# A change to a kernel

A Trainium2 kernel in Tile. Each change is traced through the code before it is run; then its result is given, and at the end why.

## The inputs

From the reference program:

~~~python
D_MODEL = 1024
BATCH = 1
SEQ = 512
DEPTH = 2
RWKV_WIDTH = D_MODEL // 2
RWKV_HEAD_DIM = 64
RWKV_HEADS = RWKV_WIDTH // RWKV_HEAD_DIM
W_LORA = 64
A_LORA = 64
G_LORA = 128
RWKV_PROJ = 3 * RWKV_WIDTH + W_LORA + A_LORA + G_LORA
RWKV_NORM_EPS = 64e-5
POOL_WINDOWS = (2, 4, 8, 16)
POOL_GROUPS = len(POOL_WINDOWS)
POOL_WIDTH = D_MODEL // 2
POOL_GROUP_DIM = POOL_WIDTH // POOL_GROUPS
EVEN_PROJ = RWKV_PROJ + POOL_WIDTH
CONV_CHANNELS = D_MODEL // 2
CONV_WIDTH = 31
RET_WIDTH = D_MODEL // 2
RET_HEAD_DIM = 64
RET_HEADS = RET_WIDTH // RET_HEAD_DIM
RET_CHUNK = 128
ROPE_BASE = 10000.0
ODD_PROJ = 2 * CONV_CHANNELS + 4 * RET_WIDTH
MIX_WIDTH = D_MODEL
MOE_GROUPS = 4
EXPERTS_PER_GROUP = 8
N_EXPERTS = MOE_GROUPS * EXPERTS_PER_GROUP
TOP_K_IN_GROUP = 2
D_EXPERT = 128
ALPHA = (2.0 * DEPTH) ** 0.25
BETA = (8.0 * DEPTH) ** -0.25
LN_EPS = 1e-5
kernel_name = "hybrid_rwkv7_pool_conformer_retention_hmoe"
_first_inputs = setup_inputs
~~~

The reference program's inputs, by name, type and shape:

~~~text
x: float32 [1, 512, 1024]
ev_w_in: float32 [1, 1024, 2304]
ev_mu: float32 [1, 1792]
ev_w0: float32 [1, 512]
ev_w2: float32 [1, 64, 512]
ev_a0: float32 [1, 512]
ev_a2: float32 [1, 64, 512]
ev_g2: float32 [1, 128, 512]
ev_k_k: float32 [1, 512]
ev_k_a: float32 [1, 512]
ev_r_k: float32 [1, 8, 64]
ev_lnx_g: float32 [1, 512]
ev_lnx_b: float32 [1, 512]
ev_pool_w: float32 [1, 4, 128, 128]
ev_pool_scale: float32 [1, 512]
ev_w_out: float32 [1, 1024, 1024]
od_w_in: float32 [1, 1024, 3072]
od_conv_w: float32 [1, 31, 512]
od_conv_b: float32 [1, 512]
od_cln_g: float32 [1, 512]
od_cln_b: float32 [1, 512]
od_gn_g: float32 [1, 512]
od_gn_b: float32 [1, 512]
od_w_out: float32 [1, 1024, 1024]
ln_mix_g: float32 [2, 1024]
ln_mix_b: float32 [2, 1024]
rg_w: float32 [2, 1024, 4]
rg_b: float32 [2, 4]
re_w: float32 [2, 1024, 32]
re_b: float32 [2, 32]
e_w1: float32 [2, 32, 1024, 128]
e_w3: float32 [2, 32, 1024, 128]
e_w2: float32 [2, 32, 128, 1024]
ln_ffn_g: float32 [2, 1024]
ln_ffn_b: float32 [2, 1024]
~~~

## The kernel

This version passes the check below. Parts that the changes do not touch are left out, as marked.

~~~python
import math
from contextlib import ExitStack
import concourse.bass as bass
import concourse.tile as tile
from concourse import mybir
from concourse.masks import make_identity
from concourse._compat import with_exitstack
F32 = mybir.dt.float32
F32R = mybir.dt.float32r
BF16 = mybir.dt.bfloat16
I32 = mybir.dt.int32
AF = mybir.ActivationFunctionType
OP = mybir.AluOpType
AX = mybir.AxisListType
PSUM = bass.MemoryType.PSUM
DRAM = bass.MemoryType.DRAM
D = 1024
S = 512
NT = S // 128
KT = D // 128
ALPHA = 4.0 ** 0.25
LN_EPS = 1e-5
# ... lines 23 to 25 left out
class Flow:
# ... lines 27 to 32 left out
        self.done = set()
        self.columns, self.warm = {}, {0: False}
        self.pe, self.V, self.A, self.G, self.D = (
            Flow.Engine(self, n, e) for n, e in (("PE", nc.tensor), ("V", nc.vector), ("A", nc.scalar), ("G", nc.gpsimd),
                                                 ("D", nc.sync)))
# ... lines 38 to 69 left out
    def note(self, e, op, args, kw, r):
# ... lines 71 to 79 left out
        if k not in self.made:
            n, ring = self.enter(out.tensor)
            bufs = out.tensor.bufs or out.tensor.tag_meta.bufs
# ... lines 83 to 90 left out
        ready = t1 + (2.0 if d == "D" else 0.0)
# ... lines 92 to 97 left out
    def enter(self, tensor):
        ring = self.rings.setdefault(tensor.tag, [])
        if tensor.name not in self.place:
            self.place[tensor.name] = len(ring)
            ring.append(tensor.name)
        return self.place[tensor.name], ring
# ... lines 104 to 118 left out
    def at(self, v, e):
        t, s = self.made.get(v.tensor.name, (0.0, "D"))
# ... lines 121 to 123 left out
    def wait(self, *keys):
        while not set(keys) <= self.done:
            yield None
    def take(self, pool, shape, name, bufs):
        taken = self.rooms.setdefault(name, [])
        while len(taken) >= bufs and not taken[-bufs]:
            yield None
        t = pool.tile(shape, F32, name=name)
        self.enter(t.tensor)
        taken.append(False)
        self.version += 1
        return t, (taken, len(taken) - 1)
    def give(self, room):
        room[0][room[1]] = True
        self.version += 1
    def run(self, streams):
        state = [[g, None] for g in streams]
        for st in state:
            st[1] = next(st[0])
        while state:
            best, moved = None, False
            k, part = divmod(self.free["PE"], self.TICK)
            short = self.columns.get(k, 0.0) < self.enough * self.lead * part / self.TICK
            for st in sorted(state, key=lambda st: not (short and st[0].__name__ == "dense")):
                while st[1] is None:
                    n = len(self.done), self.version
                    try:
                        st[1] = next(st[0])
                    except StopIteration:
                        state.remove(st)
                        moved = True
                        break
                    if st[1] is None and n == (len(self.done), self.version):
                        break
                    moved = True
                if st[1] is None:
                    continue
                e, needs = st[1]
                t = max([self.free[e]] + [self.at(v, e) for v in needs])
                if best is None or t < best[0] - self.slack:
                    best = t, st
            if best is None:
                if not moved:
                    raise RuntimeError("every stream is blocked")
                continue
            st = best[1]
            self.cur = st[0].__name__
            try:
                st[1] = next(st[0])
            except StopIteration:
                state.remove(st)
def run_streams(main, fill, ratio):
    t, credit = 0.0, 0.0
    ready = {id(g): 0.0 for g in main + fill}
    main, fill = list(main), list(fill)
    def step(group, force):
        nonlocal t
        for g in list(group):
            while ready[id(g)] <= t or force:
# ... lines 183 to 190 left out
                ready[id(g)] = t + r[1]
                return r[0]
        return None
    while main or fill:
        order = ((main, 1), (fill, 0)) if credit <= 0 else ((fill, 0), (main, 1))
        for group, m in order:
# ... lines 197 to 200 left out
        else:
            later = [ready[id(g)] for g in main + fill if ready[id(g)] > t]
# ... lines 203 to 208 left out
class Kernel:
    def __init__(self, ctx, tc, a, out, dbg=None):
        self.ctx, self.tc, self.nc, self.a, self.out, self.dbg = ctx, tc, tc.nc, a, out, dbg or {}
# ... lines 212 to 217 left out
    def setup(self):
        nc, a = self.nc, self.a
        cp = self.ctx.enter_context(self.tc.tile_pool(name="cp", bufs=1))
        self.cp = cp
        self.ident = cp.tile([128, 128], F32, name="ident")
        make_identity(nc, self.ident)
        self.x = cp.tile([128, NT, D], F32, name="x")
        self.nhalf = cp.tile([128, 1], F32, name="nhalf")
        nc.vector.memset(self.nhalf, -0.5)
        self.ones = cp.tile([128, 1], F32, name="ones")
        nc.vector.memset(self.ones, 1.0)
# ... lines 229 to 234 stand in the diff
        return t
    def x_room(self):
        t = [self.xp.tile([128, 4, S], F32R, name=f"x{n}") for n in range(4)]
        return t[:2], t[2:]
    def split(self, hi, lo, src, eng=None):
        nc = self.nc
        nc.scalar.copy(hi, src)
        (eng or nc.vector).tensor_tensor(lo, src, hi.bitcast(F32), op=OP.subtract)
    def mixer0(self):
        nc, tc, a = self.nc, self.tc, self.a
        flow = self.flow = Flow(nc)
        V, G, A, PE = flow.V, flow.G, flow.A, flow.pe
        mm = PE.matmul
        H2 = (0, 64)
        ctx = ExitStack()
        with ctx:
            enter = ctx.enter_context
            sp = enter(tc.tile_pool(name="m0", bufs=1))
            wp = enter(tc.tile_pool(name="w0", bufs=2))
            rp = enter(tc.tile_pool(name="r0", bufs=1))
            dp = enter(tc.tile_pool(name="d0", bufs=2))
            zp = enter(tc.tile_pool(name="z0", bufs=1))
            pp = enter(tc.tile_pool(name="pp", bufs=2, space=PSUM))
            pm = enter(tc.tile_pool(name="pm", bufs=2, space=PSUM))
            pi = enter(tc.tile_pool(name="pi", bufs=2, space=PSUM))
            py = enter(tc.tile_pool(name="py", bufs=1, space=PSUM))
            if MANUAL:
                enter(tc.manual_schedule())
# ... lines 263 to 266 left out
            order = [12, 4, 0, 13, 8, 5, 1, 9, 14, 6, 2, 10, 15, 7, 3, 11, 16, 17]
            items = [(W, 0, KT, 128 * ti, 128) for ti in order]
            items += [(Wo, k, 2, 512 * h, 512) for k in (4, 6, 0) for h in range(2)] + [(Wo, k, 1, 0, D) for k in (2, 3)]
# ... lines 270 to 289 left out
            flow.made[self.x.tensor.name] = 2.5, "D"
            fetch(0)
            mu = self.cols(sp, a["ev_mu"][0], 14, "mu")
            w0 = self.cols(sp, a["ev_w0"][0], 4, "w0")
            a0 = self.cols(sp, a["ev_a0"][0], 4, "a0")
            kk = self.cols(sp, a["ev_k_k"][0], 4, "kk")
# ... lines 296 to 300 left out
            lg = sp.tile([128, 4, 128], F32, name="lg")
# ... lines 302 to 331 left out
            V.tensor_scalar(omu, mu, -1.0, 1.0, op0=OP.mult, op1=OP.add)
# ... lines 333 to 335 left out
            V.tensor_scalar(nkk, kk, -1.0, None, op0=OP.mult)
# ... lines 337 to 339 left out
            done, wait = flow.done, flow.wait
            c8 = lambda t: t.rearrange("p (c t) -> p c t", t=64)
            bank = lambda pool, shape, name: flow.take(pool, [128] + shape, name, 2)
            def weights():
                for n in range(len(items)):
                    if n >= 2:
                        yield from wait(("wdone", n - 2))
                    halved[n] = yield from halve(raws.pop(n), V, "V")
                    done.add(("w", n))
                    fetch(n + 2)
            units = []
            def unit(parts):
                n = len(units)
                if n >= 2:
                    yield from wait(("read", n - 2))
                ps = None
                for k, (lhs, rhs) in enumerate(parts):
                    yield "PE", (lhs[0], lhs[1], rhs[0], rhs[1])
                    if ps is None:
                        ps = pp.tile([128, S], F32, name="pp")
                        units.append(ps)
                    for i, j in ((0, 0), (0, 1), (1, 0)):
                        mm(ps, lhs[i], rhs[j], start=k == 0 and i + j == 0, stop=k == len(parts) - 1 and i == 1)
                done.add(("unit", n))
            def dense():
                n = 0
                for n, ti in enumerate(order):
                    yield from wait(("w", n))
# ... lines 368 to 374 stand in the diff
                        n += 1
                        yield from wait(("w", n), *keys)
                        wt = halved.pop(n)
                        for t in range(NT):
                            ts = slice(128 * t, 128 * t + 128)
                            yield from unit([([q[:, k0 + k, ts] if m is pT else q[k][:, ts] for q in m],
                                              [w[:, k, :] for w in wt]) for k in range(2)])
                        done.add(("wdone", n))
                yield from wait(("w", n + 1), ("w", n + 2), ("o", 2), ("o", 3))
                wts = [halved.pop(n + 1 + k) for k in range(2)]
                for t in range(NT):
                    ts = slice(128 * t, 128 * t + 128)
                    for h in range(2):
                        yield from unit([([q[2 + k][:, ts] for q in yT], [w[:, 0, 512 * h:512 * h + 512] for w in wts[k]])
                                         for k in range(2)])
            def evacuate():
                n = 0
                for n, ti in enumerate(order):
                    yield from wait(("unit", n))
                    ps = units[n]
                    i = ti % 4
                    if ti >= 14:
                        if ti > 14:
                            yield from wait(("pooled", ti - 15))
                        yield "A", (ps,)
                        u = zp.tile([128, 16 + S], F32, name="pu")
                        G.memset(u[:, :16], 0.0)
                        A.copy(u[:, 16:], ps)
                        z[ti] = u
                    else:
                        if ti < 12 and i:
                            yield from wait(("v", i - 1) if ti // 4 == 2 else ("prep", i - 1))
                        yield "A", (ps,)
                        t = (zp if ti < 12 else sp).tile([128, S], F32, name=("zr", "zk", "zv", f"z{ti}")[ti // 4])
                        A.activation(t, ps, AF.Identity, scale=omu[:, ti:ti + 1])
                        yield "V", (t,)
                        V.scalar_tensor_tensor(t[:, 1:], ps[:, :S - 1], mu[:, ti:ti + 1], t[:, 1:], op0=OP.mult, op1=OP.add)
                        if ti == 12:
                            yield "A", (t,)
                            A.activation(t[:64], t[:64], AF.Tanh)
                        if ti == 13:
                            yield "A", (t,)
                            A.activation(t, t, AF.Sigmoid)
                        z[ti] = t
                    done.add(("z", ti))
                    done.add(("read", n))
                for scale in (ALPHA, 1.0, 1.0, 1.0):
                    for q in range(2 * NT):
                        n += 1
                        yield from wait(("unit", n))
                        t, h = (q % NT, q // NT) if n < len(order) + 6 * NT else (q // 2, q % 2)
                        yield "V", (units[n],)
# ... lines 427 to 432 stand in the diff
                f(ps)
                yield e, (ps,)
                return ps, room
            def small(lhsT, rhs):
                return product((lhsT, rhs), [S], lambda ps: mm(ps, lhsT, rhs, start=True, stop=True), "A")
            def head_sums(src):
                def f(ps):
                    for c in range(4):
                        mm(ps[:, c], src[:, 128 * c:128 * c + 128], hsel, start=True, stop=True)
                return product((src,), [4, 2], f, "V")
            def prep():
                for i in range(4):
                    ci = slice(128 * i, 128 * i + 128)
                    yield from wait(("z", 12))
                    if i:
                        yield from wait(("side", i - 1), ("G", i - 1))
                    if i >= 2:
                        yield from wait(("in", i - 2), ("o", i - 2))
                    ps, room = yield from small(wa2[:64, ci], z[12][:64])
                    sg = zp.tile([128, S], F32, name="sg")
                    A.activation(sg, ps, AF.Sigmoid, bias=w0[:, i:i + 1])
                    flow.give(room)
# ... lines 455 to 459 left out
                    A.activation(av, ps, AF.Sigmoid, bias=a0[:, i:i + 1])
                    flow.give(room)
# ... lines 462 to 464 left out
                    A.activation(pe[:, :, 1:], c8(cum), AF.Exp, scale=-EM05)
                    yield "A", (cum,)
                    pn = zp.tile([128, S], F32, name="pn")
                    A.activation(pn, cum, AF.Exp, scale=EM05)
                    pcol = dp.tile([128, 8], F32, name="pcol")
# ... lines 470 to 475 left out
                    yield from wait(("z", 4 + i))
# ... lines 477 to 485 left out
                    yield from wait(("z", i))
# ... lines 487 to 510 left out
                    yield from wait(("z", 13))
# ... lines 512 to 535 left out
            def solve():
                for i in range(4):
                    yield from wait(("ab", i))
                    if i >= 2:
                        yield from wait(("y", i - 2))
                    d = pre[i]
                    ar, b8, n2 = d["ar"], c8(d["bt"]), d["n2"]
                    by = d["by"] = dp.tile([128, 2, 4, 2, 64], F32, name="by")
                    lt, T, Tt = [], [], []
# ... lines 545 to 561 left out
                    for g in range(2):
                        yield "V", (lt[g],)
                        Tt.append(rp.tile([128, 4, 64], F32, name=f"Tt{g}"))
                        T.append(rp.tile([128, 4, 64], F32, name=f"T{g}"))
# ... lines 566 to 592 left out
                    yield from wait(("side", i))
# ... lines 594 to 636 left out
            def side():
                for i in range(4):
                    yield from wait(("ab", i))
                    if i >= 2:
                        yield from wait(("y", i - 2), ("o", i - 2))
                    if i:
                        yield from wait(("in", i - 1))
                    d = pre[i]
                    ar, n2 = d["ar"], d["n2"]
                    def turned(src, e):
                        def f(ps):
                            for c in range(4):
                                PE.transpose(ps[:, c], src(c), self.ident)
# ... lines 650 to 657 left out
                    yield from wait(("G", i))
# ... lines 659 to 662 left out
                    yield from wait(("z", 8 + i))
# ... lines 664 to 668 left out
                    yield from wait(("prep", i))
# ... lines 670 to 683 left out
                    def f(ps):
                        for h in range(2):
                            within(ps[:, h], lambda c: lk[:, h, c], lambda c: vt[:, c, h])
# ... lines 687 to 697 left out
            def states():
                for i in range(4):
                    yield from wait(("in", i))
                    if i:
                        yield from wait(("norm", i - 1))
                    d = pre[i]
                    M, R, N, by, yv, vt, wu, pcol = (d[n] for n in ("M", "R", "N", "by", "yv", "vt", "wu", "pcol"))
                    psy = d["psy"] = py.tile([128, 2, 512], F32, name="py")
                    ph = [psy[:, h, :256].rearrange("p (c v) -> p c v", v=64) for h in range(2)]
                    Sa = rp.tile([128, 8, 64], F32, name="Sa")
                    yield "PE", (yv, vt)
                    for h in range(2):
                        for c in range(4):
                            for p in H2:
                                mm(ph[h][p:p + 64, c], yv[p:p + 64, h, c], vt[p:p + 64, c, h], start=not c, stop=False,
                                   skip_group_check=True)
                    for h in range(2):
                        yield "PE", (by, wu[h])
                        for c in range(4):
                            for p in H2:
                                mm(ph[h][p:p + 64, c], by[p:p + 64, h, c, 1], wu[h][p:p + 64, c, 1], start=False, stop=False,
                                   skip_group_check=True)
                    St = N[:, 0, 0]
                    for c in range(1, 8):
                        if c < 7:
                            ps, room = yield from bank(pm, [64], "pm")
                            yield "PE", (St,)
                            for h in H2:
                                mm(ps[h:h + 64], M[h:h + 64, c // 2, c % 2], St[h:h + 64], start=True, stop=True)
                            Sn = Sa[:, c + 1]
                            V.scalar_tensor_tensor(Sn, ps, pcol[:, c:c + 1], N[:, c // 2, c % 2], op0=OP.mult, op1=OP.add)
                            flow.give(room)
                        d["S", c] = St
                        St = Sn
                    for c in (1, 0, 2, 3):
                        yield "PE", (Sa,)
                        for s in range(2):
                            for h in range(2):
                                p = h ^ s
                                if c + p:
                                    i0, o0 = H2[h], H2[p]
                                    mm(ph[h][o0:o0 + 64, c], R[i0:i0 + 64, c, p], d["S", 2 * c + p][i0:i0 + 64], start=False,
                                       stop=c == 3, skip_group_check=True)
                    d["ph"] = psy[:, :, :256].rearrange("p h (c v) -> p h c v", v=64)
                    done.add(("y", i))
            def heads():
                for i in range(4):
                    yield from wait(("y", i), ("gv", i))
                    d = pre.pop(i)
                    ph, bv, gv = (d[n] for n in ("ph", "bv", "gv"))
                    st = rp.tile([128, 2, 4, 6], F32, name="bst")
                    mv = rp.tile([128, 2, 4, 2], F32, name="bmv")
# ... lines 750 to 757 left out
                    rs = rp.tile([128, 2, 4], F32, name="rs")
# ... lines 759 to 771 left out
                    def f(ps):
                        for c in range(4):
                            PE.transpose(ps[:, c], yf[:, c], self.ident)
# ... lines 775 to 777 left out
                    flow.give(room)
                    if i == 2:
                        yield from wait("x^T")
                        room = self.xp.tile([128, 2, 2, S], F32R, name="x0")
# ... lines 782 to 784 left out
                    A.copy(yT[0][i], yg)
                    e = "V" if i == 3 else "G"
                    yield e, (yT[0][i],)
                    (V if i == 3 else G).tensor_tensor(yT[1][i], yg, yT[0][i].bitcast(F32), op=OP.subtract)
                    done.add(("o", i))
            def pools():
                for g in range(4):
                    yield from wait(("z", 14 + g))
                    u = s = z[14 + g]
                    for b in range(g + 1):
                        yield "G", (s,)
                        s2 = zp.tile([128, 16 + S], F32, name=f"ps{b % 2}")
                        m = 1 << b
                        G.memset(s2[:, :16], 0.0)
                        G.tensor_tensor(s2[:, 16:], s[:, 16:], s[:, 16 - m:16 + S - m], op=OP.add)
                        s = s2
                    yield "V", (s,)
                    pl = zp.tile([128, S], F32, name="pl", tag=f"ps{(g + 1) % 2}")
                    V.scalar_tensor_tensor(pl, s[:, 16:], 1.0 / (2 << g), u[:, 16:], op0=OP.mult, op1=OP.subtract)
                    fx = zp.tile([128, 16], F32, name="fx")
                    V.tensor_tensor(fx, s[:, 16:32], invc[:, g, :], op=OP.mult)
                    V.tensor_tensor(pl[:, :16], fx, u[:, 16:32], op=OP.subtract)
                    ps, room = yield from small(pw[:, g, :], pl)
                    yp = zp.tile([128, S], F32, name="yp", tag="pu")
                    A.activation(yp, ps, AF.Copy, scale=psc[:, g:g + 1])
                    flow.give(room)
                    yield "A", (yp,)
                    A.copy(pT[0][:, g, :], yp)
                    yield "G", (pT[0],)
# ... lines 814 to 820 stand in the diff
        mm = nc.tensor.matmul
        ctx = ExitStack()
        with ctx:
            enter = ctx.enter_context
            wp = enter(tc.tile_pool(name="w1", bufs=2))
            bp = enter(tc.tile_pool(name="b1", bufs=2))
            sp = enter(tc.tile_pool(name="m1", bufs=1))
            pp = enter(tc.tile_pool(name="pp1", bufs=2, space=PSUM))
            ptp = enter(tc.tile_pool(name="pt1", bufs=2, space=PSUM))
            psc = enter(tc.tile_pool(name="ps1", bufs=2, space=PSUM))
            pre = enter(tc.tile_pool(name="pr1", bufs=1, space=PSUM))
            W, Wo = a["od_w_in"][0], a["od_w_out"][0]
            items = [(W, 0, KT, ((512 + 128 * i, 128), (128 * i, 128))) for i in range(4)]
            items += [(W, 0, KT, ((1024 + 256 * i, 256),)) for i in range(8)]
            items += [(Wo, r, 4, ((c, 512),)) for r in (0, 4) for c in (0, 512)]
            raws, halved = {}, {}
            def fetch(n):
                if n < len(items):
                    w, r, nk, cols = items[n]
                    raws[n] = wp.tile([128, nk, sum(m for _, m in cols)], F32, name="wr")
                    at = 0
                    for c, m in cols:
                        nc.sync.dma_start(raws[n][:, :, at:at + m],
                                          w[128 * r:128 * (r + nk), c:c + m].rearrange("(k p) c -> p k c", p=128))
                        at += m
            def split(n, eng=None):
                if n in raws:
                    raw = raws.pop(n)
                    hi = wp.tile(list(raw.shape), F32R, name="wh")
                    lo = wp.tile(list(raw.shape), F32R, name="wl")
                    self.split(hi, lo, raw, eng or G)
                    halved[n] = hi, lo
            def take(n):
                split(n, V)
                fetch(n + 2)
                return halved.pop(n)
# ... lines 857 to 873 left out
            ps = ptp.tile([128, 4, 31], F32, name="pt")
# ... lines 875 to 881 left out
                    ps = ptp.tile([128, 4, 128], F32, name="pt")
# ... lines 883 to 891 left out
            us, taps, done = {}, [], set()
            def wait(*keys):
                while not set(keys) <= done:
                    yield "blocked"
# ... lines 896 to 921 left out
            def projections():
# ... lines 923 to 969 left out
                for h in range(2):
                    wt = take(12 + h)
                    for t in range(NT):
                        if t == 1:
                            split(13 + h)
                        yield from wait(("mc", t))
                        yield from out_part(wt, [m[:, :, 128 * t:128 * t + 128] for m in mc], t, h, ALPHA)
                done.add("conv out")
            def out_part(wt, m, t, h, scale):
# ... lines 979 to 984 left out
                xs = x[:, t, 512 * h:512 * h + 512]
                V.scalar_tensor_tensor(xs, xs, scale, ps, op0=OP.mult, op1=OP.add)
            def conv_norm():
                yield from wait("conv", "x^T")
                mc.extend(self.xp.tile([128, 4, S], F32R, name=f"x{j}") for j in range(2))
                for t in range(NT):
                    ts = slice(128 * t, 128 * t + 128)
                    ps = ptp.tile([128, 512], F32, name="pt")
                    for i in range(4):
                        nc.tensor.transpose(ps[:, 128 * i:128 * i + 128], acc[:, i, ts], self.ident)
                    st = bp.tile([128, 6], F32, name="cst")
                    V.bn_stats(st, ps)
                    mv = bp.tile([128, 2], F32, name="cmv")
                    V.bn_aggr(mv, st)
                    rs = bp.tile([128, 1], F32, name="crs")
# ... lines 1000 to 1004 left out
                    ps = ptp.tile([128, 4, 128], F32, name="pt")
# ... lines 1006 to 1014 left out
            def retention():
                R = None
                dmh = dm.rearrange("p (i g) t -> p g i t", g=2)
                for n in range(NT):
                    yield from wait(("qkv", n))
                    if n > 1:
                        yield from wait(("norm", n - 2))
# ... lines 1022 to 1024 left out
                    ps = ptp.tile([128, 4, 128], F32, name="pt")
# ... lines 1026 to 1030 left out
                    ps = ptp.tile([128, 4, 128], F32, name="pt")
# ... lines 1032 to 1040 left out
                    pss = [psc.tile([128, 4, 128], F32, name="ps") for g in range(2)]
# ... lines 1042 to 1074 left out
                    st = bp.tile([128, 8, 6], F32, name="rst")
                    mv = bp.tile([128, 8, 2], F32, name="rmv")
# ... lines 1077 to 1080 left out
                    rs = bp.tile([128, 8], F32, name="rrs")
# ... lines 1082 to 1085 left out
                    for g in range(2):
                        V.tensor_tensor(r8[:, g::2], prs[g], mv[:, g::2, 0].unsqueeze(2).to_broadcast([128, 4, 64]),
                                        op=OP.subtract)
                    V.tensor_tensor(r8, r8, rs.unsqueeze(2).to_broadcast([128, 8, 64]), op=OP.mult)
                    done.add(("ret", n))
                    yield 0.9, 2.0
            def ret_norm():
                for n in range(NT):
                    yield from wait(("ret", n), "gr")
                    yield 0, 3.5
                    ts = slice(128 * n, 128 * n + 128)
                    ps = ptp.tile([128, 4, 128], F32, name="pt")
                    for i in range(4):
                        nc.tensor.transpose(ps[:, i], rn[n][:, 128 * i:128 * i + 128], self.ident)
                    done.add(("norm", n))
                    yr = bp.tile([128, 4, 128], F32, name="yc")
                    for i in range(4):
                        A.activation(yr[:, i], ps[:, i], AF.Identity, scale=gng[:, i:i + 1], bias=gnb[:, i:i + 1])
                    V.tensor_tensor(yr, yr, sgr[:, :, ts], op=OP.mult)
                    mr[n] = [bp.tile([128, 4, 128], F32R, name=f"mr{j}") for j in range(2)]
                    self.split(*mr[n], yr)
                    yield 0.85, 2.5
                    done.add(("mr", n))
            def ret_out():
                yield from wait("conv out")
                wt = [take(14), take(15)]
                for t in range(NT):
                    yield from wait(("mr", t))
                    for h in range(2):
                        yield from out_part(wt[h], mr[t], t, h, 1.0)
            run_streams([ret_norm(), conv_norm(), retention()], [projections(), ret_out()], 1.0)
    def moments(self, pool, x):
        nc = self.nc
        st = pool.tile([128, 2, 6], F32, name="lst")
        for h in range(2):
            nc.vector.bn_stats(st[:, h, :], x[:, 512 * h:512 * h + 512])
        mv = pool.tile([128, 2], F32, name="lmv")
        nc.vector.bn_aggr(mv, st.rearrange("p a b -> p (a b)"))
        rs = pool.tile([128, 1], F32, name="lrs")
# ... lines 1125 to 1137 stand in the diff
        mm = nc.tensor.matmul
        ctx = ExitStack()
        with ctx:
            enter = ctx.enter_context
# ... lines 1142 to 1218 stand in the diff
                xg.append(t_)
            def small(name, *shape, dt=F32):
                return sp.tile([128] + list(shape), dt, name=name)
            gl = lg[:, :, 0:4]
            el = lg[:, :, 4:36].rearrange("p t (g e) -> p t g e", g=4)
            def first_max(src, n, ir, tag):
                m = small("fm_m" + tag, NT)
                V.tensor_reduce(m, src, axis=AX.X, op=OP.max)
                v = small("fm_v" + tag, NT, n)
                V.tensor_tensor(v, src, m.unsqueeze(2).to_broadcast([128, NT, n]), op=OP.is_equal)
                V.tensor_tensor(v, v, ir.unsqueeze(1).to_broadcast([128, NT, n]), op=OP.mult)
# ... lines 1230 to 1232 left out
                V.tensor_tensor(oh, v, vm.unsqueeze(2).to_broadcast([128, NT, n]), op=OP.is_equal)
# ... lines 1234 to 1236 left out
            V.tensor_tensor(es, el, Go.unsqueeze(3).to_broadcast([128, NT, 4, 8]), op=OP.mult)
# ... lines 1238 to 1245 left out
            def spread(dst, o):
                V.tensor_tensor(dst.rearrange("p t (g e) -> p t g e", g=4), o.unsqueeze(2).to_broadcast([128, NT, 4, 8]),
                                Go.unsqueeze(3).to_broadcast([128, NT, 4, 8]), op=OP.mult)
# ... lines 1249 to 1251 left out
            for t in range(NT):
                for u in range(t):
                    mm(pp[:, t], trb[:, 128:], M[:, u], start=u == 0, stop=False)
                mm(pp[:, t], trb[:, :128], M[:, t], start=t == 0, stop=True)
# ... lines 1256 to 1299 left out
            def fetch(p, idx):
                G.indirect_dma_start(
                    out=xg[p % NG], out_offset=None, in_=xd,
                    in_offset=bass.IndirectOffsetOnAxis(ap=idx, axis=0),
# ... lines 1304 to 1307 left out
            V.tensor_tensor(ge, gl, gm.unsqueeze(2).to_broadcast([128, NT, 4]), op=OP.subtract)
# ... lines 1309 to 1311 left out
            V.tensor_tensor(m2, m2, m1, op=OP.subtract)
# ... lines 1313 to 1316 left out
            V.reciprocal(gates[:, 0], gates[:, 0])
            V.tensor_tensor(gates[:, 1], gates[:, 0], e21, op=OP.mult)
            gb = small("gb", 2, NT, dt=BF16)
            for w in range(2, 5):
                V.tensor_copy(gb, gates)
                V.tensor_copy(dig[:, :, :, w], gb)
                if w < 4:
                    V.tensor_tensor(gates, gates, gb, op=OP.subtract)
            for c in range(2):
                digits(c, 2, 5, E, ev)
            tg = py.tile([128, 3, 16], F32, name="ptg", tag="py")
# ... lines 1328 to 1333 stand in the diff
                    ps = pt.tile([128, 4, 128], F32, name="pt")
                    for k in range(4):
                        kk = 4 * g + k
                        nc.tensor.transpose(ps[:, k], xrows[:, 128 * kk:128 * kk + 128], self.ident)
                    for k in range(4):
                        kk = 4 * g + k
                        A.activation(xt[:, kk], ps[:, k], AF.Identity, scale=gc[:, kk:kk + 1], bias=bc[:, kk:kk + 1])
                return xt
            def hidden(xt, ws, gate):
                hp = ph.tile([128, 2, 128], F32, name="ph")
                for k in range(KT):
                    for j in range(2):
                        mm(hp[64 * j:64 * j + 64], xt[:, k, 64 * j:64 * j + 64], ws[j][0][:, k],
                           start=k == 0, stop=k == KT - 1)
                hs = bp.tile([128, 128], F32, name="hs")
# ... lines 1349 to 1351 left out
            def down(hs):
                ps = pt.tile([128, 128], F32, name="pth", tag="pt")
                nc.tensor.transpose(ps, hs, self.ident)
                hT = bp.tile([128, 128], F32, name="hT")
                A.copy(hT, ps)
                return hT
            def outputs(hT, ws):
                yh = bp.tile([128, D], F32R, name="yh", bufs=4)
                yl = bp.tile([128, D], F32R, name="yl", bufs=4)
                for half in range(2):
                    ps = py.tile([128, 512], F32, name="py")
                    h = slice(512 * half, 512 * half + 512)
                    for j in range(2):
                        mm(ps[64 * j:64 * j + 64], hT[:, 64 * j:64 * j + 64], ws[j][1][:, h], start=True, stop=True)
                    self.split(yh[:, h], yl[:, h], ps)
                return yh, yl
            def places(tok):
                P = bp.tile([128, S], F32R, name="P", bufs=4)
                V.tensor_scalar(P, it, tok, None, op0=OP.is_equal)
                return P
            def combine(parts, t, half, scale):
# ... lines 1373 to 1377 left out
                xs = x[:, t, 512 * half:512 * half + 512]
                V.scalar_tensor_tensor(xs, xs, scale, ps, op0=OP.mult, op1=OP.add)
            def overflow():
# ... lines 1381 to 1397 left out
                pi = small("pi", 2, NT, dt=I32)
# ... lines 1399 to 1438 left out
            xt = columns(xg[0])
            for p in range(16):
                ws, wq = wq[:2], wq[2:]
# ... lines 1442 to 1464 left out
                xt = nxt
            wq = [load_expert(block_expert(n)) for n in range(2)]
# ... lines 1467 to 1580 left out
~~~

## The check

Each version is built for the chip and then run in the instruction-level simulator with its race detector on. The run must end, and the outputs must be finite and agree with the reference within bounds. A version can fail by a data race, a semaphore race, a deadlock, NaN or inf, wrong values, a read of memory that it has not written, or a refusal by the build. The simulator fills memory that was never written with NaN and refuses most reads of bytes that still belong to an earlier tile. Tile gives a tile its slot at its first write; tiles of one tag take their slots in the order in which the code first writes them, while other ready work may be reordered; a deadlock over slots is found when the kernel is built.

## Change 1, to the kernel above

~~~diff
--- before.py
+++ after.py
@@ -229,6 +229,7 @@
         self.idc = cp.tile([128, 64], F32, name="idc")
         nc.sync.dma_start(self.idc, a["c_id64"])
         self.xp = self.ctx.enter_context(self.tc.tile_pool(name="xp", bufs=1))
+        self.dp = self.ctx.enter_context(self.tc.tile_pool(name="dp", bufs=1, space=DRAM))
     def cols(self, pool, ap, n, name):
         t = pool.tile([128, n], F32, name=name)
         self.nc.sync.dma_start(t, ap.rearrange("(n p) -> p n", p=128))
@@ -368,7 +369,7 @@
                     wt = halved.pop(n)
                     yield from unit([([w[:, k, :] for w in wt], [x[k // 4][:, k % 4, :] for x in xT]) for k in range(KT)])
                     done.add(("wdone", n))
-                done.add("x^T")
+                done.update(("x^T", "room"))
                 for m, k0 in ((pT, 0), (pT, 2), (yT, 0)):
                     keys = [("p" if m is pT else "o", k0 + k) for k in range(2)]
                     for h in range(2):
@@ -427,6 +428,8 @@
                         xs = self.x[:, t, 512 * h:512 * h + 512]
                         V.scalar_tensor_tensor(xs, xs, scale, units[n], op0=OP.mult, op1=OP.add)
                         done.add(("read", n))
+                        if n >= len(order) + 6 * NT and h:
+                            done.add(("x", t))
             def product(needs, shape, f, e):
                 ps, room = yield from bank(pm, shape, "pm")
                 yield "PE", needs
@@ -814,7 +817,13 @@
                     G.tensor_tensor(pT[1][:, g, :], yp, pT[0][:, g, :].bitcast(F32), op=OP.subtract)
                     done.add(("pooled", g))
                     done.add(("p", g))
-            flow.run([states(), heads(), solve(), evacuate(), side(), prep(), weights(), dense(), pools()])
+            def room(pool, name):
+                def take(shape):
+                    t, r = yield from bank(pool, shape, name)
+                    return t, lambda: flow.give(r)
+                return take
+            begin = self.start(0, flow, rp, room(pi, "pi"), room(pm, "pm"))
+            flow.run([states(), heads(), solve(), evacuate(), *begin, side(), prep(), weights(), dense(), pools()])
     def mixer1(self):
         nc, tc, a, x = self.nc, self.tc, self.a, self.x
         V, G, A = nc.vector, nc.gpsimd, nc.scalar
@@ -1125,13 +1134,119 @@
         nc.vector.tensor_scalar(rs, mv[:, 1:2], LN_EPS, None, op0=OP.add)
         nc.gpsimd.tensor_tensor(rs, rs, self.nhalf, op=OP.pow)
         return mv[:, 0:1], rs
-    def normalise(self, pool, x):
-        mu, rs = self.moments(pool, x)
-        self.nc.vector.tensor_scalar(x, x, mu, rs, op0=OP.subtract, op1=OP.mult)
     def layer_norm(self, pool, x, g, b):
         mu, rs = self.moments(pool, x)
         self.nc.vector.scalar_tensor_tensor(x, x, mu, g, op0=OP.subtract, op1=OP.mult)
         self.nc.vector.scalar_tensor_tensor(x, x, rs, b, op0=OP.mult, op1=OP.add)
+    def load_expert(self, L, e, tiles, dma):
+        w13, w2 = tiles
+        if isinstance(e, int):
+            w1_, w3_, w2_ = (self.a[n][L, e] for n in ("e_w1", "e_w3", "e_w2"))
+        else:
+            w1_, w3_, w2_ = (self.a[n][L, bass.ds(e, 1)].rearrange("o p f -> (o p) f") for n in ("e_w1", "e_w3", "e_w2"))
+        dma(w13[:, :, 0, :], w1_.rearrange("(k p) f -> p k f", p=128))
+        dma(w13[:, :, 1, :], w3_.rearrange("(k p) f -> p k f", p=128))
+        dma(w2, w2_)
+        return tiles
+    def start(self, L, flow, pool, turn, sums):
+        a, x = self.a, self.x
+        V, G, A, PE, D_ = flow.V, flow.G, flow.A, flow.pe, flow.D
+        mm = PE.matmul
+        st = self.begun = {}
+        done, wait = flow.done, flow.wait
+        def ready():
+            yield from wait("room")
+            st["xt"] = self.xp.tile([128, 2, KT, 128], F32, name="x1")
+            w13 = self.xp.tile([128, KT, 2, 128], F32, name="x2")
+            rest = self.xp.tile([128, 2 * D], F32, name="x3")
+            at = D
+            def part(n):
+                nonlocal at
+                at += n
+                return rest[:, at - n:at]
+            rw = st["rw"] = part(KT * 36).rearrange("p (k e) -> p k e", e=36)
+            rb = part(36)
+            st["gc"], st["bc"] = gc, bc = part(KT), part(KT)
+            st["ri"] = part(116)
+            st["tri"] = part(256)
+            st["dv"] = part(2 * NT).rearrange("p (t w) -> p t w", w=2)
+            st["lg"] = part(NT * 36).rearrange("p (t e) -> p t e", e=36)
+            st["rc"] = rc = part(2 * 36).rearrange("p (j e) -> p j e", e=36)
+            dma = D_.dma_start
+            dma(rw[:, :, 0:4], a["rg_w"][L].rearrange("(k p) e -> p k e", p=128))
+            dma(rw[:, :, 4:36], a["re_w"][L].rearrange("(k p) e -> p k e", p=128))
+            dma(rb[:, 0:4], a["rg_b"][L].unsqueeze(0).to_broadcast([128, 4]))
+            dma(rb[:, 4:36], a["re_b"][L].unsqueeze(0).to_broadcast([128, 32]))
+            for t_, n in ((gc, "ln_mix_g"), (bc, "ln_mix_b")):
+                dma(t_, a[n][L].rearrange("(k p) -> p k", p=128))
+            dma(st["ri"], a["c_iota"])
+            dma(st["tri"], a["c_tri"])
+            dma(st["dv"], a["c_dv"])
+            st["first"] = self.load_expert(L, 0, (w13, rest[:, :D]), dma)
+            ps, give = yield from sums([2, 36])
+            yield "PE", (rw, bc)
+            for k in range(KT):
+                mm(ps[:, 0], bc[:, k:k + 1].to_broadcast([128, 128]), rw[:, k, :], start=k == 0, stop=k == KT - 1)
+            yield "G", (rw,)
+            G.tensor_tensor(rw, rw, gc.unsqueeze(2).to_broadcast([128, KT, 36]), op=OP.mult)
+            yield "PE", (rw,)
+            for k in range(KT):
+                mm(ps[:, 1], self.ones.to_broadcast([128, 128]), rw[:, k, :], start=k == 0, stop=k == KT - 1)
+            yield "V", (ps,)
+            V.tensor_tensor(rc[:, 0], ps[:, 0], rb, op=OP.add)
+            V.tensor_scalar(rc[:, 1], ps[:, 1], -1.0, None, op0=OP.mult)
+            give()
+            done.add("router")
+        def norms(t):
+            yield from wait(("x", t))
+            xs = x[:, t, :]
+            ms = pool.tile([128, 2, 6], F32, name="lst")
+            for h in range(2):
+                yield "V", (xs,)
+                V.bn_stats(ms[:, h, :], xs[:, 512 * h:512 * h + 512])
+            mv = pool.tile([128, 2], F32, name="lmv")
+            V.bn_aggr(mv, ms.rearrange("p a b -> p (a b)"))
+            rs = pool.tile([128, 1], F32, name="lrs")
+            V.tensor_scalar(rs, mv[:, 1:2], LN_EPS, None, op0=OP.add)
+            yield "G", (rs,)
+            G.tensor_tensor(rs, rs, self.nhalf, op=OP.pow)
+            st["mv", t], st["rs", t] = mv, rs
+            done.add(("mv", t))
+            yield "V", (rs,)
+            nm = pool.tile([128, 1], F32, name="lnm")
+            V.scalar_tensor_tensor(nm, mv[:, 0:1], -1.0, rs, op0=OP.mult, op1=OP.mult)
+            yield from wait(("turned", t))
+            yield "A", (nm,)
+            A.activation(xs, xs, AF.Identity, scale=rs, bias=nm)
+            A.dma_start(self.xd[128 * t:128 * t + 128, :], xs)
+        def logits(t):
+            yield from wait(("x", t), "router")
+            if t >= 2:
+                yield from wait(("lg", t - 2))
+            xt, rw, rc, lg = (st[n] for n in ("xt", "rw", "rc", "lg"))
+            for g in range(2):
+                ps, give = yield from turn([4, 128])
+                yield "PE", (x,)
+                for k in range(4):
+                    kk = 4 * g + k
+                    PE.transpose(ps[:, k], x[:, t, 128 * kk:128 * kk + 128], self.ident)
+                yield "A", (ps,)
+                A.copy(xt[:, t % 2, 4 * g:4 * g + 4], ps)
+                give()
+            done.add(("turned", t))
+            ps, give = yield from sums([36])
+            yield "PE", (xt,)
+            for k in range(KT):
+                mm(ps, xt[:, t % 2, k], rw[:, k, :], start=k == 0, stop=k == KT - 1)
+            yield from wait(("mv", t))
+            yield "V", (ps,)
+            V.scalar_tensor_tensor(lg[:, t], rc[:, 1], st["mv", t][:, 0:1], ps, op0=OP.mult, op1=OP.add)
+            give()
+            yield "V", (lg, st["rs", t])
+            V.scalar_tensor_tensor(lg[:, t], lg[:, t], st["rs", t], rc[:, 0], op0=OP.mult, op1=OP.add)
+            done.add(("lg", t))
+        self.xd = self.dp.tile([S, D], F32, name=f"xd{L}")
+        return [ready()] + [f(t) for t in range(NT) for f in (logits, norms)]
     def moe(self, L, last):
         nc, tc, a, x = self.nc, self.tc, self.a, self.x
         V, G, A = nc.vector, nc.gpsimd, nc.scalar
@@ -1142,77 +1257,42 @@
             sp = enter(tc.tile_pool(name="e", bufs=1))
             bp = enter(tc.tile_pool(name="eb", bufs=2))
             wp = enter(tc.tile_pool(name="ew", bufs=6))
-            dp = enter(tc.tile_pool(name="ed", bufs=1, space=DRAM))
             py = enter(tc.tile_pool(name="pyy", bufs=2, space=PSUM))
             pr = enter(tc.tile_pool(name="pr", bufs=2, space=PSUM))
             pt = enter(tc.tile_pool(name="pt", bufs=2, space=PSUM))
             ph = enter(tc.tile_pool(name="ph", bufs=2, space=PSUM))
-            xd = dp.tile([S, D], F32, name="xd")
-            room = [self.xp.tile([128, 2 * D], F32, name=f"x{n}") for n in range(4)]
-            rows = [room[1 - i // 2][:, D * (i % 2):D * (i % 2) + D] for i in range(4)]
-            at = D
-            def part(n):
-                nonlocal at
-                at += n
-                return room[3][:, at - n:at]
-            rw = part(KT * 36).rearrange("p (k e) -> p k e", e=36)
-            nc.sync.dma_start(rw[:, :, 0:4], a["rg_w"][L].rearrange("(k p) e -> p k e", p=128))
-            nc.sync.dma_start(rw[:, :, 4:36], a["re_w"][L].rearrange("(k p) e -> p k e", p=128))
-            rb = part(36)
-            nc.sync.dma_start(rb[:, 0:4], a["rg_b"][L].unsqueeze(0).to_broadcast([128, 4]))
-            nc.sync.dma_start(rb[:, 4:36], a["re_b"][L].unsqueeze(0).to_broadcast([128, 32]))
-            gc, bc = part(KT), part(KT)
-            for t_, n in ((gc, "ln_mix_g"), (bc, "ln_mix_b")):
-                nc.sync.dma_start(t_, a[n][L].rearrange("(k p) -> p k", p=128))
-            ri = part(116)
-            nc.sync.dma_start(ri, a["c_iota"])
+            xd = self.xd if L == 0 else None
+            def load_expert(e):
+                tiles = wp.tile([128, KT, 2, 128], F32, name="w13"), wp.tile([128, D], F32, name="w2")
+                return self.load_expert(L, e, tiles, nc.sync.dma_start)
+            if L:
+                with tc.manual_schedule():
+                    flow = Flow(nc)
+                    flow.done |= {"room"} | {("x", t) for t in range(NT)}
+                    def bank(pool, name):
+                        def take(shape):
+                            t, room = yield from flow.take(pool, [128] + shape, name, 2)
+                            return t, lambda: flow.give(room)
+                        return take
+                    flow.run(self.start(L, flow, bp, bank(pt, "pt"), bank(ph, "ph")))
+                xd = self.xd
+            st = self.begun
+            gc, bc, lg, dv, ri, tri = (st[n] for n in ("gc", "bc", "lg", "dv", "ri", "tri"))
             ir4, ir8, i64, i16 = ri[:, 0:4], ri[:, 28:36], ri[:, 36:100], ri[:, 100:116]
-            tri = part(256)
-            nc.sync.dma_start(tri, a["c_tri"])
-            dv = part(2 * NT).rearrange("p (t w) -> p t w", w=2)
-            nc.sync.dma_start(dv, a["c_dv"])
-            def load_expert(e, tiles=None):
-                w13, w2 = tiles or (wp.tile([128, KT, 2, 128], F32, name="w13"), wp.tile([128, D], F32, name="w2"))
-                if isinstance(e, int):
-                    w1_, w3_, w2_ = (a[n][L, e] for n in ("e_w1", "e_w3", "e_w2"))
-                else:
-                    w1_, w3_, w2_ = (a[n][L, bass.ds(e, 1)].rearrange("o p f -> (o p) f") for n in ("e_w1", "e_w3", "e_w2"))
-                nc.sync.dma_start(w13[:, :, 0, :], w1_.rearrange("(k p) f -> p k f", p=128))
-                nc.sync.dma_start(w13[:, :, 1, :], w3_.rearrange("(k p) f -> p k f", p=128))
-                nc.sync.dma_start(w2, w2_)
-                return w13, w2
-            wq = [load_expert(0, (room[2].rearrange("p (k j f) -> p k j f", k=KT, j=2), room[3][:, :D]))]
+            wq = [st["first"]]
+            room = [self.xp.tile([128, 2 * D], F32, name=f"x{n}") for n in (1, 0)]
+            rows = [room[i // 2][:, D * (i % 2):D * (i % 2) + D] for i in range(4)]
+            it = sp.tile([128, S], F32, name="it")
+            nc.sync.dma_start(it, a["c_tokens"])
+            wq += [load_expert(e) for e in range(1, 7)]
             for i, n in enumerate(("ln_mix_g", "ln_mix_b", "ln_ffn_g", "ln_ffn_b")):
                 nc.sync.dma_start(rows[i], a[n][L].unsqueeze(0).to_broadcast([128, D]))
-            it = sp.tile([128, S], F32, name="it")
-            nc.sync.dma_start(it, a["c_tokens"])
+            manual = ExitStack()
+            manual.enter_context(tc.manual_schedule())
             trb = sp.tile([128, 256], BF16, name="trb")
             G.tensor_copy(trb, tri)
-            wq += [load_expert(e) for e in range(1, 7)]
-            ps = ph.tile([128, 36], F32, name="ph")
-            for k in range(KT):
-                mm(ps, bc[:, k:k + 1].to_broadcast([128, 128]), rw[:, k, :], start=k == 0, stop=k == KT - 1)
-            rbb = sp.tile([128, 36], F32, name="rbb")
-            V.tensor_tensor(rbb, ps, rb, op=OP.add)
-            rwg = sp.tile([128, KT, 36], F32, name="rwg")
-            G.tensor_tensor(rwg, rw, gc.unsqueeze(2).to_broadcast([128, KT, 36]), op=OP.mult)
             NG = 4
             xg = []
-            lg = sp.tile([128, NT, 36], F32, name="lg")
-            for t in range(NT):
-                self.normalise(bp, x[:, t, :])
-                nc.scalar.dma_start(xd[128 * t:128 * t + 128, :], x[:, t, :])
-                xt = bp.tile([128, KT, 128], F32, name="xt")
-                for g in range(2):
-                    ps = pt.tile([128, 4, 128], F32, name="pt")
-                    for k in range(4):
-                        kk = 4 * g + k
-                        nc.tensor.transpose(ps[:, k, :], x[:, t, 128 * kk:128 * kk + 128], self.ident)
-                    A.copy(xt[:, 4 * g:4 * g + 4, :], ps)
-                ps = ph.tile([128, 36], F32, name="ph")
-                for k in range(KT):
-                    mm(ps, xt[:, k, :], rwg[:, k, :], start=k == 0, stop=k == KT - 1)
-                V.tensor_tensor(lg[:, t, :], ps, rbb, op=OP.add)
             for i in range(NG):
                 t_ = sp.tile([128, D], F32, name=f"xg{i}")
                 G.memset(t_, 0.0)
@@ -1328,6 +1408,7 @@
             table(tg, poh, ev, 2, 5)
             gs = small("gs", 16)
             V.tensor_reduce(gs, tg.rearrange("p w e -> p e w"), axis=AX.X, op=OP.add)
+            manual.close()
             def columns(xrows):
                 xt = bp.tile([128, KT, 128], F32, name="xt")
                 for g in range(2):
~~~

### Trace

1. The hunks, in order.
 - `setup`: adds `self.dp`, a DRAM pool.
 - `dense`: `done.update(("x^T", "room"))`.
 - `evacuate`: adds `("x", t)` marks.
 - The end of `mixer0`: adds `room(pool, name)`, and puts `start(0, ...)` streams into `flow.run`, using pools `rp` (bufs=1), `pi`, `pm`.
 - `normalise` goes. `load_expert` becomes a method. `start` adds `ready`, `norms(t)` and `logits(t)`, with tags x1, x2, x3 of `xp`, tags lst/lmv/lrs/lnm of `pool`, and DRAM `xd{L}`.
 - `moe`: drops the old prologue. For L=1 it runs `start` under `manual_schedule` with `bp` (bufs=2), `pt`, `ph`. The routing part gains a manual schedule that `manual.close()` ends.

2. Marks in `evacuate`. After the first loop n=17. The four scale passes run n=18..49, and `len(order) + 6 * NT` = 42. In the last pass t=q//2 and h=q%2, so n=43 adds ("x",0), n=45 adds ("x",1), n=49 adds ("x",3). Each mark follows the final add into both halves of that row tile. `update` with a tuple of two strings adds two keys. This closes.

3. Tags x1..x3. Does `ready` write x1, x2 or x3 while xT is still needed? "room" is added after the `dense` loop over `order` has issued every matmul on xT, so the old tiles' reads come earlier in code order. `heads` takes only x0. Later `moe` asks for x1 and x0 only, `for n in (1, 0)`. The start tile x1 (`xt`) was last read by the `logits` matmuls, which come before. `rows[i] = room[i // 2]` gives x1 for i=0,1 and x0 for i=2,3, as before. Closed.

4. Space in `rest`: 2048 elements, `at` starts at 1024. The parts are 288+36+8+8+116+256+8+144+72 = 936, ending at 1960. w2 takes [:, :1024]. x1 is 2·8·128·4 = 8 KiB, x2 is 8·2·128·4 = 8 KiB, x3 is 8 KiB, the same as before. Closed.

5. Arithmetic. rc[:,0] = sum of b·W plus the bias; rc[:,1] = minus the column sum of g·W. Then lg = rs·(ps + rc1·mean) + rc0, which equals the old value for normalised x. `nm` = -mean·rs, and the activation gives rs·x + nm. `("turned", t)` keeps the transposes of raw x ahead of the in-place write. Values agree.

6. PSUM. The two groups in `sums([2, 36])` share a bank. The first has finished before `ps[:, 1]` opens with start. By the Trainium skill's PSUM page `first_mm` clears bits and not data, so ps[:,0] survives. [4,128] fp32 is exactly 2 KiB. The one-element-wide operands broadcast by `to_broadcast` follow the old form for bc, and `self.ones` is set in `setup`. The only engines reading PSUM here are V and A; `G` touches just SBUF (`rs`, `rw`). Closed.

7. The small tiles of `norms`. Among these are `mv = pool.tile([128, 2], F32, name="lmv")`, `rs` as "lrs" and `nm` as "lnm", all without a `bufs` argument. For L=1 `pool` is `bp`, 2 slots per tag; for L=0 it is `rp`, 1 slot. Four `norms` streams share each tag. Who reads mv(t) last? `logits(t)`: `V.scalar_tensor_tensor(lg[:, t], rc[:, 1], st["mv", t][:, 0:1], ps, ...)`. rs(t) is read last by the following V instruction or by the activation in `norms(t)`, which waits for `("turned", t)`.

8. Does any wait keep the write of mv(t+2) behind the read of mv(t)? `norms(t)` begins with `yield from wait(("x", t))` and has nothing else before the writes of mv, rs and nm. `logits` has `wait(("lg", t - 2))`, which protects `xt[:, t % 2]` and not the tiles of `norms`. The other tiles in this flow (`pre`, `z`, `by`) carry such waits, for instance ("y", i-2), ("norm", i-1). Here none is printed.

9. Run L=1 by hand. `flow.done |= {"room"} | {("x", t) for t in range(NT)}`, so all four `norms` are open at once. `run` first advances each stream to its first yield. `ready` issues its DMAs and stops at `yield "PE", (rw, bc)`. `logits(0)` is blocked on "router". `norms(0..3)` each stand at `yield "V", (xs,)`, where `at` finds no entry for x in the fresh Flow, so the default is (0.0, "D"). The candidate time is V's free time, near 0.
 - norms(0): two bn_stats of 512 (about 0.6 µs each), then mv(0) and rs(0), lmv slot 1.
 - norms(1): the same, near 3 µs, lmv slot 2.
 - norms(2): its bn_stats are chosen as soon as V is free, and mv(2) is written near 4 to 5 µs of model time. It is the third lmv tile with two slots.

10. Could `logits(0)` have read mv(0) by then? It needs "router": DMAs into `rest` (the model adds 2.0 for "D"), eight matmuls, a G multiply, eight matmuls, two V ops. After that come four transposes, an A copy, four more transposes, another copy and eight matmuls. That chain passes PE, G, PE, V, PE, A, PE, A, PE before the V read, well past 5 µs. `run` picks the lowest candidate time, so norms(2) is traced first. The slot model in `note`, whose lines 83 to 90 are left out, may raise a recorded time, but a stream that yields "V", (xs,) names no slot, and only `take`/`wait` hold a stream back. The pools used through `take` have that guard; "lmv", "lrs", "lnm" do not.

11. Consequence. Everything is under `tc.manual_schedule()`, so V keeps the traced order: write mv(2), later read mv(0). The write of mv(2) needs the slot of mv(0), which is released only after all its accessors, among them the later V read in `logits(0)`. V waits on itself. The same holds for rs, since rs(2) precedes the reads of rs(0), and for nm: nm(2) may precede the activation of `norms(0)`, blocked on ("turned", 0). This is a cycle over slots, found at build time. It is no stale read, because the slot is not handed over while a reader is outstanding.

12. L=0, with one slot. ("x",0) is marked at unit 43 and ("x",1) at unit 45. `norms(1)` writes mv(1) about two units plus two bn_stats later, while `logits(0)` needs two transpose/copy rounds and eight matmuls interleaved with `dense` on PE. The margin is narrow. At any t where `norms(t+1)` gets ahead the same cycle appears, and this part comes earlier in the kernel. It depends on modelled times, so it is possible rather than certain.

13. The rest. `self.xd` is set inside `start` before `xd = self.xd` for L=1. DRAM `xd` rows are written by `A.dma_start` before the gathers, a dependency that Tile tracks. A `logits` stream holding a `sums` bank while waiting for ("mv", t) is not a Python-level block, because `norms(t)` needs only V and G. Nothing else fails.

14. Weighing. The unguarded lmv/lrs/lnm rings come first: with four open `norms` and two slots, L=1 puts mv(2) ahead of the last read of mv(0) on one in-order engine, and L=0 may do so sooner with one slot. The remaining uncertainty is the unseen builder behaviour of `manual_schedule`. The forecast is a slot deadlock at build.

Verdict before the run: it deadlocks (chance of passing: 14 in 100).

### Result

The version deadlocked.

~~~text
DeadlockException: Deadlock detected!
Tile x1_3852 (needed by I-3886, InstDMACopy from kernel.py::1289) is waiting for a slot of tag 'x1' (without tag= or offset=, a tile's tag is its name) of pool 'xp' (bufs=1); all of that tag's slots are held by x1_2758.
Tile lrs_3713 (needed by I-3714, InstTensorScalarPtr from kernel.py::44) is waiting for a slot of tag 'lrs' (without tag= or offset=, a tile's tag is its name) of pool 'r0' (bufs=1); all of that tag's slots are held by lrs_3660.
If the tiles on a line above must be live at the same time, raise bufs= for their tag or give some of them another tag.
  line 1658, in kernel: with _tile.TileContext(nc) as tc:
~~~

## Trying a fix

Step 12 found it: lrs_3713 at I-3714 needs the one slot of pool r0, held by lrs_3660, whose later reader follows it; x1_3852 at I-3886 likely waits behind the stall. Marks after the last readers must gate the next norms, for L=1 also, without spending SBUF.

~~~diff
--- before.py
+++ after.py
@@ -1200,4 +1200,6 @@
         def norms(t):
             yield from wait(("x", t))
+            if t:
+                yield from wait(("lg", t - 1), ("normed", t - 1))
             xs = x[:, t, :]
             ms = pool.tile([128, 2, 6], F32, name="lst")
@@ -1220,4 +1222,5 @@
             A.activation(xs, xs, AF.Identity, scale=rs, bias=nm)
             A.dma_start(self.xd[128 * t:128 * t + 128, :], xs)
+            done.add(("normed", t))
         def logits(t):
             yield from wait(("x", t), "router")
~~~

Every reader of lst, lmv, lrs and lnm of row t - 1 is now traced before row t writes them, so one slot suffices. No space is added. At most two logits streams can hold sums banks, and the older one can always finish, so the streams should not block one another. The x1 wait should go with the stall. A second fault in the manual routing part, or in layer 1, may have been hidden. Chance of passing: 72 in 100.

The patched version passed the check.

The run confirms that guarding each reuse cures the slot deadlock for the check; the patched version was not run on a chip. It adds more order than needed: the wait for the readers of `mv`, `rs` and `nm` stands before `bn_stats`, which writes only `lst`, and for that ring `("mv", t - 1)` would do. Layer 1 has two slots, so `t - 2` would do there. The overlap of one row's statistics with the previous row's logits is given up. The layer 1 part was not tested alone.

## Why change 1 failed

A tile can take the slot of its tag only after the last use of the tile that holds it, and that use may not stand behind the new write in a fixed order. The message shows such a stall in pool `r0`: an `lrs` tile waits for the only slot, held by another row's `rs`, which is read by the last V instruction of `logits` and by the activation of `norms`. It does not name the reader that stood behind the write. In the earlier kernel, `normalise` read `mu, rs` immediately after `moments` made them, and `bp` had two slots.

On a chip. The build stops while the instructions are being ordered, so no program exists and nothing reaches a chip.

The trace in hindsight. The forecast was right. Step 8 decided it: no printed wait guards the rings of `norms`.

Not borne out: step 14 rested the forecast first on "L=1 puts mv(2) ahead", which the message neither confirms nor refutes. The reported wait is in the layer 0 pool, on `lrs`. Step 12 named that place but called it only "possible rather than certain"; the build met it. Step 12 also spoke of mv(1), while the message names no `lmv` tile as waiting.

The message does not show the layer 1 sequence of steps 9 and 10, which rested on guessed times and on the left-out lines of `note`. The patched version keeps the shared rings and guards both layers with the same waits, so its pass does not tell whether layer 1 would have stalled.

Step 3 checked `x1`. Its line in the message likely followed from the stuck `logits`, and the patched version passed with no edit to `x1`. How `manual_schedule` treats layer 1 is not shown either: the reported wait is in `mixer0`, which enters it only `if MANUAL:`, and the value of `MANUAL` is not printed.

To carry over. When straight-line code becomes several interleaved streams under a manual schedule, check for each tile tag they share that the last use of the tile whose slot a stream takes comes before the stream's own first write, by a wait or by the order of the code, or that the tag has a slot for every open stream.
